# A change to a kernel

A Trainium2 kernel in Tile. Each change is traced through the code before it is run; then its result is given, and at the end why.

## The inputs

From the reference program:

~~~python
D_MODEL = 1024
BATCH = 1
SEQ = 256
DEPTH = 1
N_HEADS = 8
QK_NOPE_DIM = 64
QK_ROPE_DIM = 32
V_HEAD_DIM = 64
Q_LORA_RANK = 256
KV_LORA_RANK = 256
ROPE_THETA = 10000.0
ATTN_WIDTH = N_HEADS * V_HEAD_DIM
Q_BLOCK = 128
FOURIER_GROUPS = 8
FOURIER_GROUP_DIM = 64
FOURIER_WIDTH = FOURIER_GROUPS * FOURIER_GROUP_DIM
N_BRANCHES = 2
N_EXPERT_GROUPS = 4
EXPERTS_PER_GROUP = 8
N_EXPERTS = N_EXPERT_GROUPS * EXPERTS_PER_GROUP
TOP_K_INNER = 2
D_EXPERT = 256
N_ADA = 6
EPS = 1e-6
IN_SIZES = (Q_LORA_RANK, KV_LORA_RANK, QK_ROPE_DIM, FOURIER_WIDTH, N_BRANCHES * D_MODEL)
IN_SPLITS = tuple(int(v) for v in np.cumsum(IN_SIZES)[:-1])
IN_COLS = int(sum(IN_SIZES))
DEPTH_2 = 2
GRID_W = 64
CTX_LEN = 256
HEAD_DIM = 64
NA_HEADS = D_MODEL // 2 // HEAD_DIM
NA_WIN_ROWS = 8
NA_WIN_COLS = 16
DIFF_HEAD_DIM = 64
DIFF_V_DIM = 2 * DIFF_HEAD_DIM
DIFF_HEADS = D_MODEL // 2 // DIFF_V_DIM
NA_WIDTH = NA_HEADS * HEAD_DIM
DIFF_QK_WIDTH = DIFF_HEADS * 2 * DIFF_HEAD_DIM
N_MOD = 9
def setup_inputs(seed=0):
    out = dict(first_inputs(seed))
    for name, value in second_inputs(seed + 1).items():
        if name != "x":
            out[name + "_2"] = value
    return out
def setup_inputs(seed=0):
    import zlib
    import numpy as np
    out = dict(_drawn_inputs(seed))
    spreads = {}
    factors = {'g_norm_mix': 8.0,
     'g_q_lat': 8.0,
     'g_kv_lat': 8.0,
     'b_gates': 8.0,
     'g_norm_ffn': 2.821,
     'b_router_group': 6.133,
     'b_router_expert': 8.0,
     'na_rpb_2': 6.134}
    for name, (base, spread) in spreads.items():
        noise = np.random.default_rng([zlib.crc32(name.encode()), seed]).standard_normal(out[name].shape)
        drawn = base * np.exp(spread * noise) if base else spread * noise
        out[name] = __import__('jax').numpy.asarray(drawn.astype(out[name].dtype))
    for name, factor in factors.items():
        out[name] = (out[name] * factor).astype(out[name].dtype)
    return out
~~~

## The kernel

This version passes the check below. Parts that the changes do not touch are left out, as marked.

~~~python
import math
from contextlib import ExitStack, nullcontext
import numpy as np
import concourse.bass as bass
import concourse.tile as tile
from concourse import mybir
F32 = mybir.dt.float32
F32R = mybir.dt.float32r
I32 = mybir.dt.int32
ALU = mybir.AluOpType
AF = mybir.ActivationFunctionType
AX = mybir.AxisListType
D = 1024
T = 256
KD = 8
NE = 32
CAP = 64
DFF = 2816
EPS = 1e-6
THETA = 10000.0
def shape_constants():
    f = np.float32
    c = {}
    ident = np.eye(128)
    tri = (np.arange(128)[:, None] < np.arange(128)[None, :])
    d = np.arange(64)
    ang = 2 * np.pi * np.outer(d, d) / 64
    cd = np.zeros((128, 256))
    for g in range(2):
        s = slice(64 * g, 64 * g + 64)
        cd[s, 64 * g:64 * g + 64] = np.cos(ang) / 8
        cd[s, 128 + 64 * g:192 + 64 * g] = -np.sin(ang) / 8
    inv1 = (np.float32(THETA) ** (-np.arange(0, 32, 2, dtype=np.float32) / np.float32(32))).astype(f)
    rows = np.concatenate([inv1, np.arange(32, 0, -1), np.arange(4, 0, -1), 64.0 * np.arange(32), np.arange(32),
                           256.0 * np.arange(8)])
    slot = 128.0 * np.arange(16)[None, :] + np.arange(128)[:, None]
    qc = np.arange(64)
    start = np.clip(qc - 8, 0, 48)
    out = ~((qc[None, :] >= start[:, None]) & (qc[None, :] < start[:, None] + 16))
    sel = np.zeros((128, 2, 2))
    for h in range(2):
        for r in range(2):
            sel[64 * h + r, h, r] = sel[64 * h + 32 + r, h, r] = 1
    c["K_misc"] = np.concatenate(
        [ident, tri, cd, np.broadcast_to(rows, (128, rows.size)), sel.reshape(128, 4), slot], axis=1).astype(f)
    s = np.arange(256)
    ang = 2 * np.pi * (np.outer(s, s) % 256) / 256
    c["K_cs"] = (np.concatenate([np.cos(ang), np.sin(ang)], axis=1) / 16).astype(f)
    c["K_iota"] = np.broadcast_to(np.arange(256), (128, 256)).astype(f).copy()
    c["K_colout"] = np.concatenate([out[::-1], out[::-1]], axis=0).astype(np.int32)
    c["K_flip"] = np.kron(np.eye(2), np.eye(64)[::-1]).astype(f)
    t = np.arange(256)
    inv2 = (np.float32(THETA) ** (-np.arange(16, dtype=np.float32) / np.float32(16))).astype(f)
    a2 = np.concatenate([(t // 64).astype(f)[:, None] * inv2, (t % 64).astype(f)[:, None] * inv2], axis=1)
    c["K_rope2"] = np.stack([np.cos(a2.astype(np.float64)), np.sin(a2.astype(np.float64))], axis=1).astype(f)
    return c
NROW = 16 + 32 + 4 + 32 + 32 + 8
class Pool:
    def __init__(self, p, bufs):
        self.p, self.bufs = p, bufs
    def tile(self, shape, dt, tag=None, name=None, bufs=1):
        tag = tag or name
        return self.p.tile(list(shape), dt, tag=tag, name=name or tag, bufs=self.bufs.get(tag, bufs))
class Turns:
    def __init__(self, *pools):
        self.n = {}
        self.use(*pools)
    def use(self, *pools):
        self.pools = [(p[0], p[2:]) for p in pools for _ in range(p[1])]
    def tile(self, shape, dt, tag):
        i = self.n.get(tag, 0)
        self.n[tag] = i + 1
        p, own = self.pools[i % len(self.pools)]
        return p.tile(shape, dt, tag=own[0] if own else tag)
class Joined:
    def __init__(self, *parts):
        self.parts = parts
    def __getitem__(self, idx):
        a, c = idx
        j = c.start // 256
        return self.parts[j][a, slice(c.start - 256 * j, c.stop - 256 * j)]
class Background:
    def __init__(self):
        self.q, self.done, self.frac, self.hold = [], set(), 0.0, 0
        self.ctx = nullcontext
    def add(self, name, gen):
        self.q.append((name, gen))
    def step(self, n=1.0):
        if self.hold:
            self.hold -= 1
            return
        self.frac += n
        while self.frac >= 1 and self.q:
            self.frac -= 1
            self.one()
        self.frac = min(self.frac, 1.0)
    def one(self):
        name, gen = self.q[0]
        try:
            with self.ctx():
                next(gen)
        except StopIteration:
            self.q.pop(0)
            self.done.add(name)
    def need(self, *names):
        while not all(n in self.done for n in names):
            self.one()
def body(tc, A, out, dbg=None, stop=None):
    nc = tc.nc
    V, S, P, PE = nc.vector, nc.scalar, nc.gpsimd, nc.tensor
    es = ExitStack()
    dbg = dbg or (lambda n, ap: None)
    def dbg2(n, xs_):
        for t in range(2):
            dbg(n + str(t), xs_[t])
    def pool(stack, name, bufs=None, **k):
        return Pool(stack.enter_context(tc.tile_pool(name=name, bufs=1, **k)), bufs or {})
# ... lines 118 to 126 left out
    e0 = es.enter_context(ExitStack())
    c0p = pool(e0, "c0")
    nmm = [0, 6]
    def pmm(shape=(128, 512), dt=F32):
        nmm[0] = (nmm[0] + 1) % nmm[1]
        return psp.tile(shape, dt, tag="mm" if nmm[0] < 4 else "fl")
    def pfl(shape=(128, 512), dt=F32):
        return psp.tile(shape, dt, tag="fl")
    def ptr(shape=(128, 512), dt=F32):
        return psp.tile(shape, dt, tag="tr")
    def half(h):
        return slice(512 * h, 512 * h + 512)
    def tok(t):
        return slice(128 * t, 128 * t + 128)
    cc = cst.tile([128, 3, 8], F32, name="cc")
    for i, n in enumerate(["c", "c_2", "c_ctx_2"]):
        src = A[n] if n == "c_ctx_2" else A[n][0]
        (P if i else nc.sync).dma_start(cc[:, i, :], src.rearrange("(p j) -> p j", j=8))
    cact = cst.tile([128, 3, 8], F32, name="cact")
    for i in range(3):
        S.activation(cact[:, i, :], cc[:, i, :], AF.Silu)
    cs1 = c0p.tile([128, 8, 32], F32, name="cs1")
    cs2 = c0p.tile([128, 8, 32], F32, name="cs2")
    for t_, cols in ((cs1, [0]), (cs2, [1, 2])):
        V.memset(t_, 0.0)
        for i, ci in enumerate(cols):
            V.tensor_copy(t_[:, :, i], cact[:, ci, :])
    ident = cst.tile([128, 128], F32, name="ident")
    S.dma_start(ident, A["K_misc"][:, 0:128])
    misc = c0p.tile([128, 384 + NROW + 4], F32, name="misc")
    S.dma_start(misc, A["K_misc"][:, 128:512 + NROW + 4])
    tri, cdm = misc[:, 0:128], misc[:, 128:384]
    o = 384
    def nextcols(n):
        nonlocal o
        o += n
        return misc[:, o - n:o]
    inv1, desc32, desc4, base64, iota32, off256 = (nextcols(n) for n in (16, 32, 4, 32, 32, 8))
    sel = nextcols(4).rearrange("p (h r) -> p h r", h=2)
    sel_r = cst.tile([128, 2, 2], F32R, name="sel_r")
    V.tensor_copy(sel_r, sel)
    iota = c0p.tile([128, 256], F32, name="iota")
    ones = c0p.tile([128, 128], F32, name="ones")
    V.memset(ones, 1.0)
    one_r = cst.tile([128, 1], F32R, name="one_r")
    V.tensor_copy(one_r, ones[:, 0:1])
    stag = c0p.tile([128, 128], F32, name="stag")
    where = {}
    small = []
    ncol = 0
    for names, ap in ((("b_sh1", "b_sc1"), A["b_ada"][0, 0:2048].rearrange("(k p) -> k p", p=128)),
                      (("g_mix",), A["g_norm_mix"][0].rearrange("(k p) -> k p", p=128)),
                      (("g_q",), A["g_q_lat"][0].rearrange("(k p) -> k p", p=128)),
                      (("g_kv",), A["g_kv_lat"][0].rearrange("(k p) -> k p", p=128)),
                      ([f"g2_{i}{j}" for i in range(2) for j in range(3)],
                       A["norm_g_2"].rearrange("i j (k p) -> (i j k) p", p=128)),
                      (("subln",), A["diff_subln_g_2"]),
                      ([f"conv{j}" for j in range(3)], A["conv_w_2"][0].rearrange("j (k p) -> (j k) p", p=128))):
        n = ap.shape[0]
        small.append((stag[ncol:ncol + n], ap))
        for i, name in enumerate(names):
            where[name] = (ncol + i * (n // len(names)), n // len(names))
        ncol += n
    colv = cst.tile([128, ncol], F32, name="colv")
    def gcol(name):
        c0, n = where[name]
        return colv[:, c0:c0 + n]
    bg, fl = Background(), Background()
    rows = {}
    def gemv_pe(w2d, c0, st):
        ps = pmm()
        wv = w2d.rearrange("(p j) n -> p j n", j=8)
        for j in range(8):
            raw = rawp.tile([128, 1024], F32, tag="raw")
            nc.sync.dma_start(raw, wv[:, j, c0:c0 + 1024])
            for h in range(2):
                g = 2 * h + j % 2
                PE.matmul(ps[32 * g:32 * g + 32, :], st[:, j, :], raw[:, half(h)], start=j < 2, stop=j > 5)
            if j % 2 and j < 7:
                yield None
        yield ps
    def section_pe(name, w2d, c0, b1d, cidx):
        n = len(cidx)
        row = drp.tile([n, 1024], F32, name=f"row_{name}")
        for i in range(n):
            rows[name, i] = row[i:i + 1]
        for pg in gemv_pe(w2d, c0, cs1 if n == 1 else cs2):
            yield
        cp = [sm.tile([128, 512], F32R, tag=tag) for tag in ("rhi", "rlo")]
        split(pg, *cp)
        br = sm.tile([2, 1024], F32, name="gvb")
        nc.sync.dma_start(br[0:n], b1d[c0:c0 + 1024].rearrange("(o n) -> o n", o=1).to_broadcast([n, 1024]))
        for h in range(2):
            ps = ptr((n, 512))
            for i, c_ in enumerate(cp):
                PE.matmul(ps, sel_r[:, h, 0:n], c_, start=i == 0, stop=i == 1)
            V.tensor_tensor(br[0:n, half(h)], br[0:n, half(h)], ps, op=ALU.add)
        P.dma_start(row, br[0:n])
    def gemv(w2d, c0, b1d, cidx, early):
        accs = []
        for _ in cidx:
            acc = accp.tile([128, 1024], F32, tag="acc")
            P.memset(acc, 0.0)
            nc.sync.dma_start(acc[0:1, :], b1d[c0:c0 + 1024].rearrange("(o n) -> o n", o=1))
            accs.append(acc)
        wv = w2d.rearrange("(p j) n -> p j n", j=8)
        for j in range(8):
            raw = (rawp if early else mrawp).tile([128, 1024], F32, tag="raw")
            nc.sync.dma_start(raw, wv[:, j, c0:c0 + 1024])
            for acc, ci in zip(accs, cidx):
                V.scalar_tensor_tensor(acc, raw, cact[:, ci, j:j + 1], acc, op0=ALU.mult, op1=ALU.add)
            yield accs
    def section(name, w2d, c0, b1d, cidx, early=False):
        for accs in gemv(w2d, c0, b1d, cidx, early):
            yield
        for i, acc in enumerate(accs):
            row = drp.tile([1, 1024], F32, name=f"row_{name}{i}")
            rows[name, i] = row
            rs = sm.tile([2, 1024], F32, name="gvb")[0:1]
            for h in range(2):
                hi = sm.tile([128, 512], F32R, tag="rhi")
                lo = sm.tile([128, 512], F32R, tag="rlo")
# ... lines 249 to 255 left out
    def want(name, *a, pe=False, **k):
        bg.add(name, (section_pe if pe else section)(name, *a, **k))
    def bcrow(name, i=0):
        t = bcp.tile([128, 1024], F32, tag="bc")
        nc.sync.dma_start(t, rows[name, i].to_broadcast([128, 1024]))
        return t
    def ab(nsh, nsc, i, g, tag):
        st = sm.tile([16, 128], F32, name="abst", bufs=2)
        nc.sync.dma_start(st[0:8], rows[nsh, i].rearrange("o (k p) -> (o k) p", p=128))
        nc.sync.dma_start(st[8:16], rows[nsc, i].rearrange("o (k p) -> (o k) p", p=128))
        ps = ptr((128, 16))
        PE.transpose(ps, st, ident[:16, :16])
        r = sm.tile([128, 2, 8], F32, name=tag, bufs=2)
        V.scalar_tensor_tensor(r[:, 0, :], ps[:, 8:16], 1.0, g, op0=ALU.add, op1=ALU.mult)
        V.tensor_copy(r[:, 1, :], ps[:, 0:8])
        return r
    def rsqrt(v, n):
        z = sm.tile([128, n], F32, name=f"rs_z{n}", bufs=3)
        w = sm.tile([128, n], F32, name=f"rs_w{n}", bufs=3)
        vs = [v]
        for i in range(2):
            q = sm.tile([128, n], F32, name=f"rs_q{i}{n}", bufs=3)
            vs.append(q)
        V.tensor_scalar(z.bitcast(I32), v.bitcast(I32), 1, None, op0=ALU.arith_shift_right)
        V.tensor_scalar(z.bitcast(I32), z.bitcast(I32), -1, 0x5f3759df, op0=ALU.mult, op1=ALU.add)
# ... lines 281 to 290 left out
    def rms(xt, perm=False):
        xh = xhp.tile([128, 1024], F32, tag="xh")
        r = rms_r(xt, xh)
        if perm:
            V.tensor_scalar(xh.rearrange("t (j p) -> t j p", j=8), xt.rearrange("t (p j) -> t j p", j=8), r, -0.125, op0=ALU.mult, op1=ALU.mult)
        else:
            for h in range(2):
                V.tensor_scalar(xh[:, half(h)], xt[:, half(h)], r, -0.125, op0=ALU.mult, op1=ALU.mult)
        return xh
    def rms_r(xt, tmp):
        ss = sm.tile([128, 2], F32, name="ss", bufs=3)
        for h in range(2):
            S.activation(tmp[:, half(h)], xt[:, half(h)], AF.Square, scale=1.0 / 32, accum_out=ss[:, h:h + 1])
        v = sm.tile([128, 1], F32, name="rs_v", bufs=3)
        V.tensor_scalar(v, ss[:, 0:1], ss[:, 1:2], EPS, op0=ALU.add, op1=ALU.add)
        return rsqrt(v, 1)
    def tr4(src, k0, nk=4, alloc=ptr):
        ps = alloc((128, nk, 128))
        for k in range(nk):
            PE.transpose(ps[:, k, :], src[:, 128 * (k0 + k):128 * (k0 + k) + 128], ident)
        return ps
    def affine(i, dst, src, a, b):
        if i % 2:
            V.tensor_scalar(dst, src, a, b, op0=ALU.mult, op1=ALU.add)
        else:
            S.activation(dst, src, AF.Identity, scale=a, bias=b)
    def split(src, hi, lo):
        S.copy(hi, src)
        return V.tensor_tensor(lo, src, hi.bitcast(F32), op=ALU.subtract)
    def xpair(w, ntok, tag="xT"):
        return [(w.tile([128, 4, ntok], F32R, tag=tag + "h"), w.tile([128, 4, ntok], F32R, tag=tag + "l")) for _ in range(2)]
    def percol(pairs):
        return [(hi[:, k, :], lo[:, k, :]) for hi, lo in pairs for k in range(4)]
    def norm_T(w, xx, mod, alloc=ptr, wu=None):
        pairs = xpair(w, 256)
        for t in range(2):
            xh = rms(xx[t])
            for b in range(2):
                ps = tr4(xh, 4 * b, alloc=alloc)
                u = (wu or w).tile([128, 4, 128], F32, tag="u", bufs=2)
                for k in range(4):
                    affine(k, u[:, k, :], ps[:, k, :], mod[:, 0, 4 * b + k:4 * b + k + 1], mod[:, 1, 4 * b + k:4 * b + k + 1])
                last = split(u, pairs[b][0][:, :, tok(t)], pairs[b][1][:, :, tok(t)])
        bg.ctx = lambda: tc.issue_after(last.ins)
        return percol(pairs)
    def wrows(w2d, k0, nk, c0, n):
        return w2d[128 * k0:128 * (k0 + nk), c0:c0 + n].rearrange("(k p) n -> p k n", p=128)
    def wtile(w, w2d, k0, nk, c0, n, rawp=rawp):
        ws = w2d if isinstance(w2d, tuple) else (w2d,)
        step = 1024 // (n * len(ws)) or 1
        res = []
        for k in range(0, nk, step):
            m = min(step, nk - k)
            raw = rawp.tile([128, m, n * len(ws)], F32, tag="raw")
            for j, src in enumerate(ws):
                nc.sync.dma_start(raw[:, :, n * j:n * j + n], wrows(src, k0 + k, m, c0, n))
            hi = w.tile([128, m, n * len(ws)], F32R, tag="whi")
            lo = w.tile([128, m, n * len(ws)], F32R, tag="wlo")
# ... lines 349 to 351 left out
    def mm3(ps, xh, xl, wh, wl, start, stop):
        PE.matmul(ps, xh, wh, start=start, stop=False)
        PE.matmul(ps, xh, wl, start=False, stop=False)
        PE.matmul(ps, xl, wh, start=False, stop=stop)
    def tick(rate):
        bg.step(rate)
        fl.step(FLD)
    def proj(w, xT, w2d, c0, n, groups, rate=0.0, pre=None, blocks=None):
        blocks = blocks or list(range(0, len(xT), 4))
        last = blocks[-1] + 3
        res = {}
        ws = {}
        for g, tts in enumerate(groups):
            for t in tts:
                res[t] = pmm((128, n))
# ... lines 367 to 378 left out
    def resid(w, xt, cs_, ps, gate, s=None, tag="pr", bufs=2):
        tm = w.tile([128, 512], F32, tag=tag, bufs=bufs)
        if s is None:
            V.tensor_tensor(tm, ps, gate[:, cs_], op=ALU.mult)
        else:
            V.scalar_tensor_tensor(tm, ps, s, gate[:, cs_], op0=ALU.mult, op1=ALU.mult)
        V.tensor_tensor(xt[:, cs_], xt[:, cs_], tm, op=ALU.add)
    w_ada, b_ada, w_fin, b_fin = A["w_ada"][0], A["b_ada"][0], A["w_ada_final"], A["b_ada_final"]
    mw, mb = A["mod_w_2"], A["mod_b_2"]
    x = [xp.tile([128, 1024], F32, tag="x") for _ in range(2)]
    ab1 = cst.tile([128, 2, 8], F32, name="ab1")
    bm = sm.tile([128, 8], F32, name="bm")
    for s_ in (1, 0):
        for ps in gemv_pe(w_ada, 1024 * s_, cs1):
            pass
        cp = sm.tile([128, 512], F32, tag=("rlo", "rhi")[s_])
        S.copy(cp, ps)
        if s_:
            for t in range(2):
                nc.sync.dma_start(x[t], A["x"][0, tok(t), :])
            for dst, src in small:
                nc.sync.dma_start(dst, src)
            ps = ptr((128, ncol))
            PE.transpose(ps, stag[:ncol, :], ident[:ncol, :ncol])
            V.tensor_copy(colv, ps)
            V.scalar_tensor_tensor(bm, gcol("b_sc1"), 1.0, gcol("g_mix"), op0=ALU.add, op1=ALU.mult)
        ps = ptr((128, 8))
        for k in range(8):
            PE.matmul(ps[:, k:k + 1], cp[:, tok(k % 4)], sel[:, k // 4, 0:1], start=True, stop=True)
        if s_:
            V.tensor_tensor(ab1[:, 0, :], ps, gcol("g_mix"), op=ALU.mult)
            V.tensor_tensor(ab1[:, 0, :], ab1[:, 0, :], bm, op=ALU.add)
        else:
            V.tensor_tensor(ab1[:, 1, :], ps, gcol("b_sh1"), op=ALU.add)
    srcs = {"a": (w_ada, b_ada, [0]), "f": (w_fin, b_fin, [0]), "m": (mw[0], mb[0], [1, 2])}
    for n, src, s_, on_pe in FIRST:
        w_, b_, ci = srcs[src]
        want(n, w_, 1024 * s_, b_, ci, **{"pe" if on_pe else "early": True})
    for i in range(2):
        for s_ in range(0 if i else 3, 9):
            want(f"m{i}_{s_}", mw[i], 1024 * s_, mb[i], [1, 2] if i == 0 and s_ < 5 else [1])
    e1 = es.enter_context(ExitStack())
    w = pool(e1, "w1", dict(whi=4, wlo=4, xTh=2, xTl=2, zn=2, qk=2, pr=2, pT=3, acc=1))
# ... lines 422 to 424 left out
    brow = w.tile([4, 512], F32, tag="pr")
    nc.sync.dma_start(brow, A["b_gates"].rearrange("o (g n) -> (o g) n", g=4))
    bh = w.tile([4, 512], F32R, name="bh")
    bl = w.tile([4, 512], F32R, name="bl")
    split(brow, bh, bl)
    sel4 = w.tile([4, 4], F32R, name="sel4")
    V.tensor_copy(sel4, ident[0:4, 0:4])
    pos_i = w.tile([128, 2], I32, name="pos_i")
    with nc.allow_non_contiguous_dma("256 positions"):
        nc.sync.dma_start(pos_i, A["positions"][0].rearrange("(t p) -> p t", p=128))
    pos = w.tile([128, 2], F32, name="pos")
    V.tensor_copy(pos, pos_i)
    ang = w.tile([128, 2, 16], F32, name="ang")
    for t in range(2):
        V.tensor_scalar(ang[:, t, :], inv1, pos[:, t:t + 1], None, op0=ALU.mult)
    trig = w.tile([128, 2, 2, 16], F32, name="trig")
    parts = []
    rest = 2 * math.pi
    for _ in range(3):
        e = math.floor(math.log2(rest)) - 7
        q = math.floor(rest / 2.0 ** e) * 2.0 ** e
        parts.append(q)
        rest -= q
    parts.append(float(np.float32(rest)))
    MAGIC = 12582912.0
    for i, shift in enumerate([math.pi / 2, 0.0]):
        kk = w.tile([128, 2, 16], F32, name="kk")
        red = w.tile([128, 2, 16], F32, name="red", bufs=2)
        V.tensor_scalar(kk, ang, shift, 1.0 / (2 * math.pi), op0=ALU.add, op1=ALU.mult)
        V.tensor_scalar(kk, kk, MAGIC, None, op0=ALU.add)
        V.tensor_scalar(kk, kk, -MAGIC, None, op0=ALU.add)
        src = ang
        for q in parts:
            V.scalar_tensor_tensor(red, kk, -q, src, op0=ALU.mult, op1=ALU.add)
            src = red
        if shift:
            V.tensor_scalar(red, red, shift, None, op0=ALU.add)
# ... lines 462 to 464 left out
    def rope(dst, src, nh):
        cb = cos1.rearrange("p t (o f) -> p t o f", o=1).to_broadcast([128, 2, nh, 16])
        sb = sin1.rearrange("p t (o f) -> p t o f", o=1).to_broadcast([128, 2, nh, 16])
        x1, x2 = src[:, :, :, 0:16], src[:, :, :, 16:32]
        ta, tb, td = (w.tile([128, 2, nh, 16], F32, tag="pT") for _ in range(3))
        te = w.tile([128, 2, nh, 16], F32, tag="pr")
        V.tensor_tensor(ta, x1, cb, op=ALU.mult)
        V.tensor_tensor(tb, x2, sb, op=ALU.mult)
        V.tensor_tensor(td, x2, cb, op=ALU.mult)
        V.tensor_tensor(te, x1, sb, op=ALU.mult)
        V.tensor_tensor(dst[:, :, :, 0:16], ta, tb, op=ALU.subtract)
        V.tensor_tensor(dst[:, :, :, 16:32], td, te, op=ALU.add)
    bg.hold = 2
    psz = proj(w, uT, w_in, 0, 512, [[0], [1]], R1)
    pskr = proj(w, uT, w_in, 512, 32, [[0, 1]])
    wq = w.tile([128, 2, 768], F32, tag="gates", bufs=2)
    nc.sync.dma_start(wq, A["w_uq"][0].rearrange("(k p) h d -> p k (h d)", p=128))
    wkv = w.tile([128, 2, 2, 512], F32, tag="gates", bufs=2)
# ... lines 483 to 485 left out
    ss = w.tile([128, 4], F32, name="ss4")
    zn = [w.tile([128, 512], F32, tag="zn") for t in range(2)]
# ... lines 488 to 491 left out
    V.tensor_scalar(ss, ss, EPS, None, op0=ALU.add)
# ... lines 493 to 497 left out
    znT = accp.tile([128, 4, 256], F32, tag="acc")
    c0 = where["g_q"][0]
    for t in range(2):
        ps = tr4(zn[t], 0)
# ... lines 502 to 506 left out
    kr0 = w.tile([128, 2, 1, 32], F32, name="kr0")
    for t in range(2):
        V.tensor_copy(kr0[:, t, 0, :], pskr[t])
    kr = w.tile([128, 2, 1, 32], F32, name="kr")
    rope(kr, kr0, 1)
    qf = w.tile([128, 2, 8, 96], F32, name="qf")
    kf = w.tile([128, 2, 8, 96], F32, name="kf")
    vf = [w.tile([128, 512], F32, tag="zn") for t in range(2)]
# ... lines 515 to 520 left out
        ps = pmm()
# ... lines 522 to 524 left out
        ps = pmm()
# ... lines 526 to 531 left out
    fin = [xhp.tile([128, 512], F32, tag="xh") for _ in range(2)]
    for t in range(2):
        S.copy(fin[t], psf[t])
    cs = accp.tile([128, 2, 512], F32, tag="acc")
    nc.sync.dma_start(cs, A["K_cs"].rearrange("(t p) n -> p t n", p=128))
    fT = []
    def fourier(c):
        ps = pmm()
        for t in range(2):
            PE.matmul(ps, fin[t][:, 128 * c:128 * c + 128], cs[:, t, :], start=t == 0, stop=t == 1)
        f1 = w.tile([128, 512], F32, tag="f1")
        S.copy(f1, ps)
        ps2 = pmm((128, 256))
        PE.matmul(ps2, cdm[:, 0:128], f1[:, 0:256], start=True, stop=False)
        PE.matmul(ps2, cdm[:, 128:256], f1[:, 256:512], start=False, stop=True)
        pair = (w.tile([128, 256], F32R, tag="fTh", bufs=4), w.tile([128, 256], F32R, tag="fTl", bufs=4))
        split(ps2, *pair)
        fT.append(pair)
    gates = [w.tile([128, 2048], F32, tag="gates", bufs=2) for _ in range(2)]
    def gate_chunk(g):
        def pre(ps):
            PE.matmul(ps, sel4[:, g:g + 1].to_broadcast([4, 128]), bh, start=False, stop=False)
            PE.matmul(ps, sel4[:, g:g + 1].to_broadcast([4, 128]), bl, start=False, stop=True)
        pss = proj(w, uT, w_in, 1056 + 512 * g, 512, [[0, 1]], R1, pre)
        for t in range(2):
            S.copy(gates[t][:, 512 * g:512 * g + 512], pss[t])
    scale = 96.0 ** -0.5
    aT = []
    for hp in range(4):
        pTs = []
        for h in (2 * hp, 2 * hp + 1):
# ... lines 563 to 566 left out
            qk = w.tile([96, 2, 256], F32, tag="qk")
# ... lines 568 to 572 left out
            nm = w.tile([128, 2], F32, name="nm", bufs=2)
            sums = w.tile([128, 2], F32, name="sums", bufs=2)
            V.tensor_reduce(nm, ps, axis=AX.X, op=ALU.max)
            V.tensor_scalar(nm, nm, -scale, None, op0=ALU.mult)
            pr = w.tile([128, 2, 256], F32, tag="pr")
# ... lines 578 to 586 left out
            pT = w.tile([128, 2, 256], F32, tag="pT")
# ... lines 588 to 597 left out
        pair = (w.tile([128, 256], F32R, tag="aTh", bufs=4), w.tile([128, 256], F32R, tag="aTl", bufs=4))
# ... lines 599 to 607 left out
    rw = c0p.tile([128, 8, 36], F32, name="rw")
    nc.sync.dma_start(rw[:, :, 0:4], A["w_router_group"][0].rearrange("(p j) n -> p j n", j=8))
    nc.sync.dma_start(rw[:, :, 4:36], A["w_router_expert"][0].rearrange("(p j) g e -> p j (g e)", j=8))
    rb = c0p.tile([1, 36], F32, name="rb")
# ... lines 612 to 614 left out
    A2 = c0p.tile([128, 8], F32, name="A2")
    B2 = c0p.tile([128, 8], F32, name="B2")
    g2 = c0p.tile([128, 8], F32, name="g2")
# ... lines 618 to 620 left out
    V.scalar_tensor_tensor(A2, A2, 1.0, g2, op0=ALU.add, op1=ALU.mult)
    mrg = [w.tile([128, 1024], F32, tag="qk"[t] + "f") for t in range(2)]
    mT = xpair(w, 256)
    for h in range(2):
        pa = proj(w, aT, A["w_branch_attn"][0], 512 * h, 512, [[0, 1]], R1)
        pf = proj(w, fT, A["w_branch_fourier"][0], 512 * h, 512, [[0, 1]], R1)
        for t in range(2):
            tm = w.tile([128, 512], F32, tag="pr")
# ... lines 629 to 652 left out
    xc = [xcp.tile([128, 1024], F32, tag="xc") for _ in range(2)]
    tT = [w.tile([128, 4, 256], F32, tag="raw") for _ in range(2)]
    tT_d = drp.tile([128, 8, 256], F32, name="tT_d")
    xq = [(w.tile([128, 1024], F32R, name=f"xqh{t}"), w.tile([128, 1024], F32R, name=f"xql{t}")) for t in range(2)]
    slotid = w.tile([128, 16], F32, name="slotid")
# ... lines 658 to 669 left out
    def st(shape, name):
        return w.tile(shape, F32, name=name)
    def bro(ap2, n):
        return ap2.rearrange("p (t o) -> p t o", o=1).to_broadcast([128, 2, n])
    def rowc(ap, n):
        return ap.rearrange("p (o n) -> p o n", o=1).to_broadcast([128, 2, n])
    lg = ptr((128, 2, 36))
# ... lines 677 to 680 left out
    def first_max(v, n, desc, name, oh):
        mx = st([128, 2], name + "m")
        V.tensor_reduce(mx, v, axis=AX.X, op=ALU.max)
        V.tensor_tensor(oh, v, bro(mx, n), op=ALU.is_equal)
        V.tensor_tensor(oh, oh, rowc(desc, n), op=ALU.mult)
        mi = st([128, 2], name + "i")
        V.tensor_reduce(mi, oh, axis=AX.X, op=ALU.max)
        V.tensor_tensor(oh, oh, bro(mi, n), op=ALU.is_equal)
        return mx
    BIG = 1e30
# ... lines 691 to 697 left out
    O = st([128, 2, 2, 32], "O")
# ... lines 699 to 702 left out
    M = st([128, 2, 32], "M")
    V.tensor_tensor(M, O[:, 0], O[:, 1], op=ALU.add)
    ps = ptr((128, 3, 32))
# ... lines 706 to 714 left out
    V.tensor_tensor(dsl, dsl, ovf, op=ALU.add)
# ... lines 716 to 724 left out
    def router_rest():
        dia = w.tile([128, 4, 128], F32, tag="csg")
# ... lines 727 to 734 left out
        V.tensor_tensor(e2_, m2, m1, op=ALU.subtract)
# ... lines 736 to 738 left out
        V.tensor_reduce(den, gex, axis=AX.X, op=ALU.add)
# ... lines 740 to 746 left out
        for dst, wt in ((comb, wi.rearrange("p i t -> p (i t)")), (combo, wio)):
# ... lines 748 to 757 left out
    cmb_h = w.tile([128, 2, 32], F32R, name="cmb_h")
    cmb_l = w.tile([128, 2, 32], F32R, name="cmb_l")
    cnt_i = w.tile([128, 1], I32, name="cnt_i")
# ... lines 761 to 763 left out
    wg_, wu_, wd_ = A["w_expert_gate"][0], A["w_expert_up"][0], A["w_expert_down"][0]
    def onehot(dst, tmp, a0, a1, s1, s2):
        V.tensor_scalar(tmp, a0, s1, None, op0=ALU.is_equal)
        V.scalar_tensor_tensor(dst, a1, s2, tmp, op0=ALU.is_equal, op1=ALU.add)
    def load_gu(e_gate, e_up, b):
        raw = ering.tile([128, 2, 2, 256], F32, tag="raw")
        for i, src in enumerate((e_gate, e_up)):
            nc.sync.dma_start(raw[:, i], src.rearrange("(p j) n -> p j n", j=8)[:, 2 * b:2 * b + 2, :])
        return raw
    def load_dn(e_down, s_):
        raw = ering.tile([128, 1024], F32, tag="raw")
        nc.sync.dma_start(raw, e_down.rearrange("(p s) n -> p s n", s=2)[:, s_])
        return raw
    def hidden(pg, wcol, pre="", bufs=2):
        sg = w.tile([128, 256], F32, tag=pre + "sg", bufs=bufs)
        S.activation(sg, pg[:, 0:256], AF.Silu)
        hh = w.tile([128, 2, 128], F32, tag=pre + "hh", bufs=bufs)
        V.scalar_tensor_tensor(hh, pg[:, 256:512].rearrange("t (p s) -> t s p", s=2), wcol,
                               sg.rearrange("t (p s) -> t s p", s=2), op0=ALU.mult, op1=ALU.mult)
        return hh
    def hidden_T(hh, pre="", bufs=2):
        ps = ptr((128, 2, 128))
        for s_ in range(2):
            PE.transpose(ps[:, s_, :], hh[:, s_, :], ident)
        hT = w.tile([128, 2, 128], F32, tag=pre + "hT", bufs=bufs)
        V.tensor_copy(hT, ps)
        return hT
    def gather(g):
        for t in range(2):
            tmp = w.tile([128, 256], F32, tag="oh2")
            Sg = w.tile([128, 256], F32R, tag="Sg")
            onehot(Sg, tmp, iota, iota, ddg[:, t, g:g + 1], ddg[:, 2 + t, g:g + 1])
            Ss[g].append(Sg)
        for k2 in range(0, 8, 2):
            ps = pmm((128, 2, 256))
            for k in (k2, k2 + 1):
# ... lines 800 to 804 left out
                xg = w.tile([128, 256], F32, tag="XG")
                affine(k, xg, ps[:, k - k2, :], A2[:, k:k + 1], B2[:, k:k + 1])
                XGs[g].append(xg)
    def slot_weights(g):
        ps = ptr((128, 2, 2))
        for pl in range(2):
            p = 2 * g + pl
            n = 0
            for t in range(2):
                for c_ in (cmb_h, cmb_l):
                    PE.matmul(ps[:, pl, :], Ss[g][t][:, tok(pl)], c_[:, t, 2 * p:2 * p + 2], start=n == 0, stop=n == 3)
                    n += 1
        V.tensor_copy(wslot[0:64, 2 * g:2 * g + 2], ps[0:64, :, 0])
        V.tensor_copy(wslot[64:128, 2 * g:2 * g + 2], ps[64:128, :, 1])
    def overflow():
        most = nc.values_load(cnt_i[0:1, 0:1], min_val=0, max_val=T)
        with tc.If(most > CAP):
            for t in range(2):
                for h in range(2):
                    ox = w.tile([128, 512], F32, tag="o_w", bufs=2)
                    V.tensor_tensor(ox, xq[t][0][:, half(h)].bitcast(F32), xq[t][1][:, half(h)].bitcast(F32), op=ALU.add)
                    ps = tr4(ox, 0)
                    ot = w.tile([128, 4, 128], F32, tag="o_w", bufs=2)
# ... lines 828 to 830 left out
            ecur = w.tile([128, 1], F32, name="ecur")
            V.memset(ecur, -1.0)
            with tc.For_i(0, NE, 1) as e:
                V.tensor_scalar(ecur, ecur, 1.0, None, op0=ALU.add)
                pick = w.tile([128, 32], F32, name="o_pick")
                V.tensor_scalar(pick, iota32, ecur, None, op0=ALU.is_equal)
                we = w.tile([128, 2], F32, name="o_we")
                so = w.tile([128, 2, 32], F32, name="o_so")
# ... lines 839 to 843 left out
                for t in range(2):
                    pg = ptr()
                    for k in range(8):
                        ot = w.tile([128, 128], F32, name="o_t")
                        nc.sync.dma_start(ot, tT_d[:, k, tok(t)])
                        ow = w.tile([128, 2, 256], F32, tag="o_w", bufs=2)
# ... lines 850 to 853 left out
                    for h in range(2):
                        py = ptr()
                        for f in range(2):
                            ow = w.tile([128, 512], F32, tag="o_w", bufs=2)
# ... lines 858 to 860 left out
    hid = drp.tile([128, 22, 256], F32, name="hid")
    def ctx_up():
        wg, wu = A["ffn_w_gate_2"][0, 0], A["ffn_w_up_2"][0, 0]
        for fc in range(0, 22, 2):
            pss = []
            for src in (wg, wu):
# ... lines 867 to 875 left out
                if src is wg:
                    sg = w.tile([128, 2, 256], F32, tag="csg")
# ... lines 878 to 883 left out
    def expert_down(p):
        wdn = [[load_dn(wd_[e], s_) for e in (2 * p, 2 * p + 1)] for s_ in range(2)]
        hT = hidden_T(hhs[p])
        tmp = w.tile([128, 256], F32, tag="oh2")
        ST = w.tile([128, 256], F32R, tag="ST", bufs=2)
        onehot(ST, tmp, drow[:, 0, :], drow[:, 1, :], slotid[:, p:p + 1], slotid[:, p:p + 1])
        ys = []
        for h in range(2):
# ... lines 892 to 896 left out
            ys.append([w.tile([128, 512], F32R, tag=tag) for tag in ("yh", "yl")])
# ... lines 898 to 906 left out
    for g in range(8):
# ... lines 908 to 911 left out
        XG = XGs[g]
        for pl in range(2):
# ... lines 914 to 919 left out
            if p == 10:
                bg.need("scf", "shf")
                ering.use((rawp, RAW), (w, EW), (xhp, 2, "xh"))
                scb, shb = (accp.tile([128, 1024], F32, tag="acc") for _ in range(2))
                gfb = ering.tile([128, 1024], F32, tag="raw")
# ... lines 925 to 948 left out
    def final_norm():
        for t in range(2):
            xh = xhp.tile([128, 1024], F32, tag="xh")
            r = rms_r(x[t], xh)
            for h in range(2):
                V.scalar_tensor_tensor(xh[:, half(h)], x[t][:, half(h)], r, scb[:, half(h)], op0=ALU.mult, op1=ALU.mult)
                V.tensor_tensor(x[t][:, half(h)], xh[:, half(h)], shb[:, half(h)], op=ALU.add)
    def ctx_down():
        for h in range(2):
            ps = [pfl() for _ in range(2)]
            for f in range(0, 22, 2):
                hr = rawp.tile([128, 2, 256], F32, tag="raw")
                nc.sync.dma_start(hr, hid[:, f:f + 2, :])
                hi, lo = (w.tile([128, 2, 256], F32R, tag="csg") for _ in range(2))
# ... lines 963 to 972 left out
    def ffn(i, f, xT, gate, rate):
        wg, wu, wd = A["ffn_w_gate_2"][i, f], A["ffn_w_up_2"][i, f], A["ffn_w_down_2"][i, f]
        hT = []
        for fc in range(0, 22, 4):
            nf = min(4, 22 - fc)
            hs = [w.tile([128, 512], F32, tag="sg", bufs=3) for _ in range(2)]
# ... lines 979 to 996 left out
            for s2 in range(0, nf, 2):
# ... lines 998 to 1001 left out
                hi = w.tile([128, 2, 256], F32R, tag="hTh")
                lo = w.tile([128, 2, 256], F32R, tag="hTl")
# ... lines 1004 to 1007 left out
        ps = [[pmm() for _ in range(2)] for _ in range(2)]
# ... lines 1009 to 1033 left out
        def gate():
            bg.need(names[2])
            return bcrow(names[2])
# ... lines 1037 to 1068 left out
    lv = mrawp.tile([128, 4, 64], F32, tag="raw")
    nc.sync.dma_start(lv.rearrange("p a d -> p (a d)"), A["diff_lambda_2"].rearrange("o a d -> o (a d)").to_broadcast([128, 256]))
    lp = w.tile([128, 2, 64], F32, name="lp")
    V.tensor_tensor(lp, lv[:, 0:4:2, :], lv[:, 1:4:2, :], op=ALU.mult)
    ls = w.tile([128, 2], F32, name="ls")
    V.tensor_reduce(ls, lp, axis=AX.X, op=ALU.add)
    S.activation(ls, ls, AF.Exp)
    nlam = w.tile([128, 1], F32, name="nlam")
    V.tensor_tensor(nlam, ls[:, 1:2], ls[:, 0:1], op=ALU.subtract)
    V.tensor_scalar(nlam, nlam, -lam_init, None, op0=ALU.add)
    subg = w.tile([128, 1], F32, name="subg")
    V.tensor_scalar(subg, gcol("subln"), 1.0 - lam_init, None, op0=ALU.mult)
    rt = w.tile([128, 2, 2, 32], F32, name="rt2")
    nc.sync.dma_start(rt, A["K_rope2"].rearrange("(t p) i f -> p t i f", p=128))
    colout = w.tile([128, 64], I32, name="colout")
    nc.sync.dma_start(colout, A["K_colout"])
    flip = w.tile([128, 128], F32, name="flip")
    nc.sync.dma_start(flip, A["K_flip"])
    neg = w.tile([128, 64], F32, name="neg")
# ... lines 1088 to 1090 left out
    qT = {n: w.tile([128, 4, 256], F32, name=n) for n in ("qa", "qb")}
    kT = {n: w.tile([128, 4, 512], F32, name=n) for n in ("ka", "kb")}
    vv = {n: [w.tile([128, 512], F32, tag=n) for _ in range(4)] for n in ("va", "vb")}
    w_ai = A["attn_w_in_2"][0]
    def qkv(n, c0):
        pss = proj(wp, xT, w_ai, c0, 512, [[0, 1]] if n[0] == "q" else [[0, 1], [2, 3]], BG3)
        for t, ps in pss.items():
# ... lines 1098 to 1100 left out
            tk = xhp.tile([128, 512], F32, tag="xh")
            if n[1] == "b" and t < 2:
# ... lines 1103 to 1105 left out
                for dst, f1, f2, op in ((d1, cb, sb, ALU.subtract), (d2, sb, cb, ALU.add)):
                    ta = w.tile([128, 8, 32], F32, tag="pr")
                    tb = w.tile([128, 8, 32], F32, tag="pr")
# ... lines 1109 to 1118 left out
    ss8 = w.tile([128, 8], F32, name="ss8")
    dnb = bcp.tile([128, 2, 512], F32, tag="bc")
    dn = [dnb[:, t, :] for t in range(2)]
    for h in range(4):
        pT = xcp.tile([128, 4, 256], F32, tag="xc")
        for t in range(2):
            prs, rs = [], []
            for m in range(2):
# ... lines 1127 to 1129 left out
                nm = w.tile([128, 1], F32, name="nm", bufs=4)
                V.tensor_reduce(nm, ps, axis=AX.X, op=ALU.max)
                V.tensor_scalar(nm, nm, -0.125, None, op0=ALU.mult)
                pr = w.tile([128, 512], F32, tag="pr")
                su = w.tile([128, 1], F32, name="su", bufs=4)
# ... lines 1135 to 1153 left out
    V.tensor_scalar(ss8, ss8, EPS, None, op0=ALU.add)
    r8 = rsqrt(ss8, 8)
    for t in range(2):
        for h in range(4):
            V.tensor_scalar(dn[t][:, tok(h)], dn[t][:, tok(h)], r8[:, 4 * t + h:4 * t + h + 1], -0.125, op0=ALU.mult, op1=ALU.mult)
        ps = tr4(dn[t], 0)
        u = ff.tile([128, 4, 128], F32, tag="u", bufs=2)
        V.tensor_scalar(u, ps, subg, None, op0=ALU.mult)
        split(u, mT[1][0][:, :, tok(t)], mT[1][1][:, :, tok(t)])
    rpb = A["na_rpb_2"]
    for hp in range(4):
        pTs = [xcp.tile([128, 4, 256], F32, tag="xc") for _ in range(2)]
        bias = []
        for i in range(2):
            h = 2 * hp + i
            bi = w.tile([128, 6, 64], F32, tag="bias", bufs=2)
# ... lines 1170 to 1176 left out
        for t in range(2):
            for i in range(2):
# ... lines 1179 to 1183 left out
                pr = w.tile([128, 512], F32, tag="pr")
                nm = w.tile([128, 1], F32, name="nm", bufs=4)
                V.tensor_reduce(nm, ps, axis=AX.X, op=ALU.max)
                V.tensor_scalar(nm, nm, -0.125, None, op0=ALU.mult)
                su = w.tile([128, 1], F32, name="su", bufs=4)
# ... lines 1189 to 1201 left out
    for h in range(2):
        pss = proj(wp, mT, A["attn_w_out_2"][0], 512 * h, 512, [[0], [1]] if h else [[0, 1]], BG3, blocks=[4, 0])
        for t in range(2):
            resid(w, x[t], half(h), pss[t], gt)
# ... lines 1206 to 1218 left out
    uT = w.tile([128, 8, 258], F32, name="uT")
    P.memset(uT[:, :, 0:1], 0.0)
    P.memset(uT[:, :, 257:258], 0.0)
    vT = w.tile([128, 8, 256], F32, name="vT")
    for h in range(2):
        uk = [w.tile([128, 512], F32, tag="uk", bufs=4) for t in range(2)]
# ... lines 1225 to 1231 left out
        for k in range(4 * h, 4 * h + 4):
            for j in range(3):
                c0 = where[f"conv{j}"][0] + k
                cw = colv[:, c0:c0 + 1]
                if j == 0:
                    V.tensor_scalar(vT[:, k, :], uT[:, k, 0:256], cw, None, op0=ALU.mult)
                else:
                    V.scalar_tensor_tensor(vT[:, k, :], uT[:, k, j:j + 256], cw, vT[:, k, :], op0=ALU.mult, op1=ALU.add)
    mT2 = xpair(w, 256, "m")
    for h in range(2):
        pb = proj(wp, xT, w_ci, 512 * h, 512, [[0, 1]], 1.0)
        for t in range(2):
            bgt = w.tile([128, 512], F32, tag="uk", bufs=4)
            S.copy(bgt, pb[t])
            ps = tr4(bgt, 0)
            u = ff.tile([128, 4, 128], F32, tag="u", bufs=2)
# ... lines 1248 to 1252 left out
    for h in range(2):
        pss = proj(wp, mT2, A["conv_w_out_2"][0], 512 * h, 512, [[0], [1]] if h else [[0, 1]], 1.0)
        for t in range(2):
            resid(w, x[t], half(h), pss[t], gt)
    e3.close()
    lat_ffn(1, 1, 6, "g2_12", BG4)
    fgb = mrawp.tile([128, 1024], F32, tag="raw")
    nc.sync.dma_start(fgb, A["final_g_2"].rearrange("(o n) -> o n", o=1).to_broadcast([128, 1024]))
    V.tensor_scalar(fgb, fgb, -0.125, None, op0=ALU.mult)
    for t in range(2):
        xh = xhp.tile([128, 1024], F32, tag="xh")
# ... lines 1264 to 1268 left out
RAW, EW, AWB, FFB, YB = 8, 4, 3, 2, 2
LAG = 1
FLR, BGE, FLD, FL0 = 0.6, 1.0, 0.8, 3
BG1, BG2, BG3, BG4 = 2.3, 1.0, 1.2, 0.8
PIF = 2
TAIL = 2
XGN = 9
FIRST = (("gt1", "a", 2, 1), ("sh2", "a", 3, 1), ("sc2", "a", 4, 1), ("m0_0", "m", 0, 1), ("m0_1", "m", 1, 1), ("gt2", "a", 5, 0), ("m0_2", "m", 2, 1), ("scf", "f", 1, 1), ("shf", "f", 0, 1))
_INS = ['x', 'c', 'positions', 'w_ada', 'b_ada', 'g_norm_mix', 'w_in', 'g_q_lat', 'g_kv_lat', 'w_uq', 'w_uk', 'w_uv',
        'w_branch_attn', 'w_branch_fourier', 'b_gates', 'w_out', 'g_norm_ffn', 'w_router_group', 'b_router_group',
        'w_router_expert', 'b_router_expert', 'w_expert_gate', 'w_expert_up', 'w_expert_down', 'w_ada_final',
        'b_ada_final', 'g_norm_final', 'c_2', 'ctx_2', 'c_ctx_2', 'mod_w_2', 'mod_b_2', 'norm_g_2', 'ffn_w_gate_2',
        'ffn_w_up_2', 'ffn_w_down_2', 'attn_w_in_2', 'attn_w_out_2', 'na_rpb_2', 'diff_lambda_2', 'diff_subln_g_2',
        'conv_w_in_2', 'conv_w_out_2', 'conv_w_2', 'final_g_2']
_OUTS = [((1, 256, 1024), 'float32')]
def kernel(**inputs):
# ... lines 1285 to 1288 left out
    arrays, A = {}, {}
    given = {n: np.ascontiguousarray(inputs[n]) for n in _INS}
    given.update(shape_constants())
    for name, a in given.items():
        arrays[f"in_{name}_dram"] = a
        A[name] = nc.dram_tensor(f"in_{name}_dram", a.shape, mybir.dt.from_np(a.dtype), kind="ExternalInput").ap()
    shape, dtype = _OUTS[0]
    out = nc.dram_tensor("out_0_dram", shape, mybir.dt.from_np(np.dtype(dtype)), kind="ExternalOutput").ap()
    with _tile.TileContext(nc) as tc:
# ... lines 1298 to 1301 left out
~~~

## The check

Each version is built for the chip and then run in the instruction-level simulator with its race detector on. The run must end, and the outputs must be finite and agree with the reference within bounds. A version can fail by a data race, a semaphore race, a deadlock, NaN or inf, wrong values, a read of memory that it has not written, or a refusal by the build. The simulator fills memory that was never written with NaN and refuses most reads of bytes that still belong to an earlier tile. Tile gives a tile its slot at its first write; tiles of one tag take their slots in the order in which the code first writes them, while other ready work may be reordered; a deadlock over slots is found when the kernel is built. The race detector takes semaphore waits and drains, with what follows from them, as order. Queue order serves between TensorE's matmuls and transposes, except in the row-tile case below; on another engine it does not order a compute instruction's write after an earlier compute instruction's read, whatever the distance. It also counts as data races, when nothing orders them, two engines on one PSUM bank and 32-partition quadrant, reads included; two matmuls from different row tiles of one tiling mode into one bank and quadrant; and two Pool instructions in which different Q7 cores both read or both write the same 16 partitions, the cores being counted from each operand's start partition. A wait on an engine's compute instruction covers its earlier compute instructions. Most reads of SBUF or PSUM bytes last written under another tensor's name are refused, padding included.

## Change 1, to the kernel above

~~~diff
--- before.py
+++ after.py
@@ -54,6 +54,12 @@
     a2 = np.concatenate([(t // 64).astype(f)[:, None] * inv2, (t % 64).astype(f)[:, None] * inv2], axis=1)
     c["K_rope2"] = np.stack([np.cos(a2.astype(np.float64)), np.sin(a2.astype(np.float64))], axis=1).astype(f)
     return c
+SMALL = (("b_sh1", "b_sc1"), ("g_mix",), ("g_q",), ("g_kv",), [f"g2_{i}{j}" for i in range(2) for j in range(3)], ("subln",),
+         [f"conv{j}" for j in range(3)])
+def packed(a):
+    small = (a["b_ada"][0, 0:2048], a["g_norm_mix"], a["g_q_lat"], a["g_kv_lat"], a["norm_g_2"], a["diff_subln_g_2"], a["conv_w_2"])
+    return {"P_c": np.stack([np.reshape(a[n], (128, 8)) for n in ("c", "c_2", "c_ctx_2")], axis=1),
+            "P_small": np.concatenate([np.reshape(v, (-1, 128)) for v in small])}
 NROW = 16 + 32 + 4 + 32 + 32 + 8
 class Pool:
     def __init__(self, p, bufs):
@@ -139,9 +145,7 @@
     def tok(t):
         return slice(128 * t, 128 * t + 128)
     cc = cst.tile([128, 3, 8], F32, name="cc")
-    for i, n in enumerate(["c", "c_2", "c_ctx_2"]):
-        src = A[n] if n == "c_ctx_2" else A[n][0]
-        (P if i else nc.sync).dma_start(cc[:, i, :], src.rearrange("(p j) -> p j", j=8))
+    nc.sync.dma_start(cc, A["P_c"])
     cact = cst.tile([128, 3, 8], F32, name="cact")
     for i in range(3):
         S.activation(cact[:, i, :], cc[:, i, :], AF.Silu)
@@ -152,9 +156,7 @@
         for i, ci in enumerate(cols):
             V.tensor_copy(t_[:, :, i], cact[:, ci, :])
     ident = cst.tile([128, 128], F32, name="ident")
-    S.dma_start(ident, A["K_misc"][:, 0:128])
     misc = c0p.tile([128, 384 + NROW + 4], F32, name="misc")
-    S.dma_start(misc, A["K_misc"][:, 128:512 + NROW + 4])
     tri, cdm = misc[:, 0:128], misc[:, 128:384]
     o = 384
     def nextcols(n):
@@ -170,23 +172,14 @@
     V.memset(ones, 1.0)
     one_r = cst.tile([128, 1], F32R, name="one_r")
     V.tensor_copy(one_r, ones[:, 0:1])
-    stag = c0p.tile([128, 128], F32, name="stag")
+    ncol = A["P_small"].shape[0]
+    stag = c0p.tile([ncol, 128], F32, name="stag")
     where = {}
-    small = []
-    ncol = 0
-    for names, ap in ((("b_sh1", "b_sc1"), A["b_ada"][0, 0:2048].rearrange("(k p) -> k p", p=128)),
-                      (("g_mix",), A["g_norm_mix"][0].rearrange("(k p) -> k p", p=128)),
-                      (("g_q",), A["g_q_lat"][0].rearrange("(k p) -> k p", p=128)),
-                      (("g_kv",), A["g_kv_lat"][0].rearrange("(k p) -> k p", p=128)),
-                      ([f"g2_{i}{j}" for i in range(2) for j in range(3)],
-                       A["norm_g_2"].rearrange("i j (k p) -> (i j k) p", p=128)),
-                      (("subln",), A["diff_subln_g_2"]),
-                      ([f"conv{j}" for j in range(3)], A["conv_w_2"][0].rearrange("j (k p) -> (j k) p", p=128))):
-        n = ap.shape[0]
-        small.append((stag[ncol:ncol + n], ap))
+    o = 0
+    for names, n in zip(SMALL, (16, 8, 2, 2, 48, 1, 24)):
         for i, name in enumerate(names):
-            where[name] = (ncol + i * (n // len(names)), n // len(names))
-        ncol += n
+            where[name] = (o + i * (n // len(names)), n // len(names))
+        o += n
     colv = cst.tile([128, ncol], F32, name="colv")
     def gcol(name):
         c0, n = where[name]
@@ -394,12 +387,13 @@
         cp = sm.tile([128, 512], F32, tag=("rlo", "rhi")[s_])
         S.copy(cp, ps)
         if s_:
+            nc.sync.dma_start(ident, A["K_misc"][:, 0:128])
+            nc.sync.dma_start(stag, A["P_small"])
+            nc.sync.dma_start(misc, A["K_misc"][:, 128:512 + NROW + 4])
             for t in range(2):
                 nc.sync.dma_start(x[t], A["x"][0, tok(t), :])
-            for dst, src in small:
-                nc.sync.dma_start(dst, src)
             ps = ptr((128, ncol))
-            PE.transpose(ps, stag[:ncol, :], ident[:ncol, :ncol])
+            PE.transpose(ps, stag, ident[:ncol, :ncol])
             V.tensor_copy(colv, ps)
             V.scalar_tensor_tensor(bm, gcol("b_sc1"), 1.0, gcol("g_mix"), op0=ALU.add, op1=ALU.mult)
         ps = ptr((128, 8))
@@ -1289,6 +1283,7 @@
     arrays, A = {}, {}
     given = {n: np.ascontiguousarray(inputs[n]) for n in _INS}
     given.update(shape_constants())
+    given.update(packed(given))
     for name, a in given.items():
         arrays[f"in_{name}_dram"] = a
         A[name] = nc.dram_tensor(f"in_{name}_dram", a.shape, mybir.dt.from_np(a.dtype), kind="ExternalInput").ap()
~~~

### Trace

1. The hunks in order.
 - Module level: adds `SMALL` and `packed(a)`, which builds `P_c` and `P_small` on the host.
 - `cc`: three DMAs on two queues become one, `nc.sync.dma_start(cc, A["P_c"])`.
 - `ident` and `misc`: both `S.dma_start` loads are removed from the place where the tiles are made.
 - `stag`: shape goes from [128, 128] to [ncol, 128]. The `small` list is gone, `where` is filled from constant counts, and the name `o` is reused.
 - Loop `for s_ in (1, 0)`: under `if s_:` the sync queue now loads `ident`, `stag` and `misc`, then `x`. The transpose takes all of `stag`.
 - `kernel`: adds `given.update(packed(given))`.

2. `packed`, first entry. `np.reshape(a[n], (128, 8))` is applied to `c`, `c_2` and `c_ctx_2`, each of 1024 elements. The old view was `"(p j) -> p j", j=8`, which puts element 8p+j at [p, j], and a row-major reshape to (128, 8) does the same. `np.stack(..., axis=1)` gives (128, 3, 8), with index i in the order 0, 1, 2 of `cc[:, i, :]`. That is the shape of `cc`. The DMA is SBUF from DRAM with dim 0 as partitions, which is legal. The values are the same, and the consumer `S.activation(cact[:, i, :], cc[:, i, :], AF.Silu)` follows the write. This closes clean.

3. `packed`, second entry. Rows of 128:
 - `b_ada[0, 0:2048]`: 2048/128 = 16.
 - `g_norm_mix`: 8.
 - `g_q_lat`: 256/128 = 2. `g_kv_lat`: 2.
 - `norm_g_2`: 2·3·8 = 48.
 - `diff_subln_g_2`: 1, since `DIFF_V_DIM` is 128.
 - `conv_w_2`: 3·8 = 24.

 The sum is 16+8+2+2+48+1+24 = 101. The constants `(16, 8, 2, 2, 48, 1, 24)` agree, so `ncol` = 101.

4. `where`, first trips and last. `b_sh1` is (0, 8), `b_sc1` is (8, 8), `g_mix` is (16, 8), `g_q` is (24, 2), `g_kv` is (26, 2). The six `g2_ij` start at 28 and step by 8 up to 68. `subln` is (76, 1), and `conv0..2` are at 77, 85 and 93, ending at 101. These equal the old offsets. The flattening order i, j, k of `norm_g_2` matches `"i j (k p) -> (i j k) p"`. Closed.

5. Name `o`. Does the new `o = 0` disturb `nextcols`, which has `nonlocal o`? Every printed call of `nextcols` comes earlier: the generator over `(16, 32, 4, 32, 32, 8)` is unpacked at once, and `sel = nextcols(4)` follows it. The slices were taken with `o` running from 384 to 384+124+4 = 512. No printed call comes later. Closed by that unpacking line.

6. `stag` and the transpose. `nc.sync.dma_start(stag, A["P_small"])` writes all 101 partitions of 128 columns. `PE.transpose(ps, stag, ident[:ncol, :ncol])` has `ps` as (128, 101), and `stag` is exactly the former `stag[:ncol, :]`. The operand starts at partition 0. `ident` is written by the DMA placed two lines above the `stag` consumer. The semaphores come from the tile dependencies. Closed.

7. Readers of `ident` between its creation and its new load. In printed order after `ident = cst.tile(...)` come the `misc` views, `sel_r`, `ones`, `one_r`, the function definitions, `x`, `ab1`, `bm`, and then the first `gemv_pe(w_ada, 1024, cs1)`. `gemv_pe` reads `st`, which is `cs1`, and `raw`. `cs1` is filled by `V.memset(t_, 0.0)` and the copies from `cact`, without `ident`. `ab`, `tr4` and `hidden_T` use `ident`, but only when called, which is later. The background generators are added only after the loop. So `ident` is first read by the transpose of step 6, after its load. Closed.

8. Readers of `misc` in the same stretch. Its views are `tri`, `cdm`, `inv1`, `desc32`, `desc4`, `base64`, `iota32`, `off256` and `sel`. Creating a view reads nothing. The next lines, however, are an instruction:
 `sel_r = cst.tile([128, 2, 2], F32R, name="sel_r")`
 `V.tensor_copy(sel_r, sel)`
 Was this copy moved by the diff? The first `body` hunk after `cc` ends at `def nextcols(n):`, old line 160. The next starts at `V.memset(ones, 1.0)`, old line 170. Between them stand `nonlocal o`, `o += n`, `return`, the six-name unpacking, `sel = ...`, `sel_r = ...`, the copy, `iota` and `ones`: nine lines, 161 to 169. All are unchanged, so the copy stays where it was.

9. Who writes the bytes of `sel` before that copy? `sel` is columns 508 to 511 of `misc`. The former writer was `S.dma_start(misc, A["K_misc"][:, 128:512 + NROW + 4])`, directly under the tile's creation, and it is deleted. The only writer left in the printed code is `nc.sync.dma_start(misc, ...)` inside `if s_:`, traced after the whole first `gemv_pe`, so many instructions later. Could the scheduler still put the load first? Dependencies are taken from the access history in trace order. The copy finds no earlier write of `misc`, so it gets no read-after-write edge. The later DMA is recorded as a write after that read and must wait for it, which fixes the wrong order instead of mending it.

10. What the copy then meets. `misc` is a `c0p` tile that has not been given a slot by any write, because a slot comes with the first write. The copy reads a tile with nothing written under its name. If the read is let through, the bytes are unwritten and hold NaN. `sel_r` would then be NaN and would reach `PE.matmul(ps, sel_r[:, h, 0:n], c_, ...)` in `section_pe`, used by `gt1` and others. The unwritten read comes before any such NaN in an output. Whether the builder or the simulator reports it, the fault is the same read.

11. Remaining reads of `misc`. `PE.matmul(ps[:, k:k + 1], cp[:, tok(k % 4)], sel[:, k // 4, 0:1], ...)` runs in the trip `s_` = 1 after the new load, and again for `s_` = 0. `inv1`, `cdm` and `iota32` are read later still. These are sound. `one_r` is copied from `ones`, which `V.memset(ones, 1.0)` has written.

12. The `x` loads follow the three loads on the sync queue. They touch separate tiles, and queue order carries no meaning for their values. Moving a load from ACT to SP keeps it a plain copy, legal on HWDGE.

13. Weighing. The host packing, the offsets, `stag` and `ident` hold. One fault stands, and it is present on every schedule: `V.tensor_copy(sel_r, sel)` is traced before anything has written `misc`. A slot deadlock reported by the builder, or a NaN seen first, would be other faces of it and are less likely as the named failure. The forecast is a read of memory never written.

Verdict before the run: it reads memory that it has not written, or goes out of bounds (chance of passing: 3 in 100).

### Result

The version read memory that it had not written, or went out of bounds.

~~~text
RuntimeError: Attempt to read data for sbuf tensor misc_98 (id: 11) accessed memory that's uninitialized
~~~

## Trying a fix

Steps 8 to 10 found it: `misc_98` in the message is the tile `misc`, read through `sel` by `V.tensor_copy(sel_r, sel)` before its moved load. The copy has to follow that load; moving it there keeps the deferred load, and `sel_r` has no earlier reader.

~~~diff
--- before.py
+++ after.py
@@ -167,5 +167,4 @@
     sel = nextcols(4).rearrange("p (h r) -> p h r", h=2)
     sel_r = cst.tile([128, 2, 2], F32R, name="sel_r")
-    V.tensor_copy(sel_r, sel)
     iota = c0p.tile([128, 256], F32, name="iota")
     ones = c0p.tile([128, 128], F32, name="ones")
@@ -391,4 +390,5 @@
             nc.sync.dma_start(stag, A["P_small"])
             nc.sync.dma_start(misc, A["K_misc"][:, 128:512 + NROW + 4])
+            V.tensor_copy(sel_r, sel)
             for t in range(2):
                 nc.sync.dma_start(x[t], A["x"][0, tok(t), :])
~~~

The copy now has the `misc` load as its recorded writer and waits for it. `sel_r` is read only in `section_pe`, whose generators are added after the loop. No tile, tag or byte count changes. The remaining risk is a left-out line or a second fault in the new load order that the early stop hid; the printed readers of `ident`, `stag` and `misc` all follow their loads, so a pass is likely. Chance of passing: 93 in 100.

The patched version passed the check.

The run confirms that the copy reads `misc` after a write; the patched version was not run on a chip. The patch cures the fault: the copy gains the dependency that it lacked. No part of the change is given up.

## Why change 1 failed

The first half of the rule comes from the check: for most reads, bytes must be written before they are read. The second is that in straight code like this, Tile by itself, from the access history, draws a read-after-write wait only to a write already traced. Before the change, `S.dma_start(misc, ...)` directly under the tile's creation protected the copy.

A chip would be harmed too (not run). By the code, `sel_r` would take whatever lay in SBUF and is never refilled, yet it is the operand that sums the partial rows in `section_pe`, so the modulation rows would be wrong.

The trace in hindsight. Steps 8 and 9 decided it; their line numbers and columns hold.

Step 6 is false in "placed two lines above the `stag` consumer". The `ident` load is the first of the three new loads; the `stag` load, the `misc` load, the two-line `x` loop and `ps = ptr((128, ncol))` stand between it and the transpose, so in change 1 it is six lines above. The order it claims still holds.

Step 13 allowed that a NaN might be seen first; the message shows that the read itself is reported. The patched version keeps the packing, `where`, `stag` and `ident` changes, and passes the check with them.

To carry over. When a load is moved later, list every instruction that reads the tile or any view of it between the old and new places, including lines the diff does not show, and check that each still follows a write.
